# A change to a kernel

A Trainium2 kernel in Tile. Each change is traced through the code before it is run; then its result is given, and at the end why.

## The inputs

From the reference program:

~~~python
D_MODEL = 2048
BATCH = 1
SEQ = 256
DEPTH = 1
LRU_WIDTH = D_MODEL
LRU_HEADS = 16
LRU_HEAD_DIM = LRU_WIDTH // LRU_HEADS
CONV_W = 4
LRU_C = 8.0
HEAD_DIM = 128
N_Q_HEADS = 16
N_KV_HEADS = 4
GQA_GROUP = N_Q_HEADS // N_KV_HEADS
WINDOW = 128
ATTN_WIDTH = N_Q_HEADS * HEAD_DIM
KV_WIDTH = N_KV_HEADS * HEAD_DIM
N_BRANCHES = 2
C_IN = 2 * LRU_WIDTH + ATTN_WIDTH + 2 * KV_WIDTH + N_BRANCHES * D_MODEL
SPLITS = tuple(np.cumsum([LRU_WIDTH, LRU_WIDTH, ATTN_WIDTH, KV_WIDTH, KV_WIDTH]).tolist())
FFN_HIDDEN = int(math.ceil(8 * D_MODEL / 3 / 256) * 256)
N_MOD = 6
EPS = 1e-6
kernel_name = "hybrid_rglru_swa_sink_adaln_block"
_drawn_inputs = setup_inputs
def setup_inputs(seed: int = 0) -> dict:
    key = jax.random.key(seed)
    ks = jax.random.split(key, 24)
    f32 = jnp.float32
    def nrm(k, shape, scale):
        return jax.random.normal(k, shape, f32) * scale
    a0 = jax.random.uniform(ks[11], (DEPTH, LRU_WIDTH), f32, 0.9, 0.999)
    p0 = a0 ** (1.0 / LRU_C)
    lru_lambda = jnp.log(p0) - jnp.log1p(-p0)
    return {
        "x": nrm(ks[0], (BATCH, SEQ, D_MODEL), 1.0),
        "c": nrm(ks[1], (BATCH, D_MODEL), 1.0),
        "ada_w": nrm(ks[2], (DEPTH, D_MODEL, N_MOD * D_MODEL), D_MODEL ** -0.5),
        "ada_b": nrm(ks[3], (DEPTH, N_MOD * D_MODEL), 0.01),
        "norm1_g": 1.0 + nrm(ks[4], (DEPTH, D_MODEL), 0.02),
        "w_in": nrm(ks[5], (DEPTH, D_MODEL, C_IN), D_MODEL ** -0.5),
        "b_in": nrm(ks[6], (DEPTH, C_IN), 0.01),
        "conv_w": nrm(ks[7], (DEPTH, CONV_W, LRU_WIDTH), CONV_W ** -0.5),
        "conv_b": nrm(ks[8], (DEPTH, LRU_WIDTH), 0.01),
        "lru_wa": nrm(ks[9], (DEPTH, LRU_HEADS, LRU_HEAD_DIM, LRU_HEAD_DIM), LRU_HEAD_DIM ** -0.5),
        "lru_ba": nrm(ks[10], (DEPTH, LRU_WIDTH), 0.01),
        "lru_wx": nrm(ks[12], (DEPTH, LRU_HEADS, LRU_HEAD_DIM, LRU_HEAD_DIM), LRU_HEAD_DIM ** -0.5),
        "lru_bx": nrm(ks[13], (DEPTH, LRU_WIDTH), 0.01),
        "lru_lambda": lru_lambda,
        "sinks": nrm(ks[14], (DEPTH, N_Q_HEADS), 0.5),
        "w_lru_out": nrm(ks[15], (DEPTH, LRU_WIDTH, D_MODEL), LRU_WIDTH ** -0.5),
        "w_attn_out": nrm(ks[16], (DEPTH, ATTN_WIDTH, D_MODEL), ATTN_WIDTH ** -0.5),
        "w_o": nrm(ks[17], (DEPTH, D_MODEL, D_MODEL), D_MODEL ** -0.5),
        "norm2_g": 1.0 + nrm(ks[18], (DEPTH, D_MODEL), 0.02),
        "w_ffn_in": nrm(ks[19], (DEPTH, D_MODEL, 2 * FFN_HIDDEN), D_MODEL ** -0.5),
        "w_ffn_out": nrm(ks[20], (DEPTH, FFN_HIDDEN, D_MODEL), FFN_HIDDEN ** -0.5),
        "final_g": 1.0 + nrm(ks[21], (D_MODEL,), 0.02),
    }
def setup_inputs(seed=0):
    import zlib
    import numpy as np
    out = dict(_drawn_inputs(seed))
    spreads = {}
    factors = {'ada_b': 2.782,
     'norm1_g': 4.259,
     'b_in': 4.816,
     'conv_b': 5.821,
     'lru_ba': 40.35,
     'lru_bx': 27.97,
     'sinks': 7.97,
     'norm2_g': 4.583,
     'final_g': 7.701}
    for name, (base, spread) in spreads.items():
        noise = np.random.default_rng([zlib.crc32(name.encode()), seed]).standard_normal(out[name].shape)
        drawn = base * np.exp(spread * noise) if base else spread * noise
        out[name] = __import__('jax').numpy.asarray(drawn.astype(out[name].dtype))
    for name, factor in factors.items():
        out[name] = (out[name] * factor).astype(out[name].dtype)
    return out
~~~

## The kernel

This version passes the check below. Parts that the changes do not touch are left out, as marked.

~~~python
import math
from contextlib import ExitStack
import concourse.bass as bass
import concourse.tile as tile
from concourse import mybir
from concourse.masks import make_identity
from concourse._compat import with_exitstack
F32 = mybir.dt.float32
F32R = mybir.dt.float32r
AF = mybir.ActivationFunctionType
ALU = mybir.AluOpType
AX = mybir.AxisListType
PSUM = bass.MemoryType.PSUM
P = 128
D = 2048
S = 256
NK = D // P
# ... lines 18 to 22 left out
CH = 1024
# ... lines 24 to 26 left out
V_CB = V_CW + 64
V_BA, V_BX, V_LAM = V_CB + 16, V_CB + 32, V_CB + 48
V_ADA = V_CB + 64
V_SINK = V_ADA + 96
# ... lines 31 to 38 stand in the diff
N_PIECES, N_F, K_FIRST = 3, 4, 2
H_0 = 2.0
H_US = 0.07
AHEAD_T = 2.5
SLACK = (2.0, 2.0, 3.0)
LATE = 1.0
# ... lines 45 to 47 left out
SEVEN = tuple(range(6, 36, 4))
SEVEN_1, SLAB_7 = (4, 6, 10, 12), 1
SLAB_G = 4
# ... lines 51 to 57 stand in the diff
    ctx: ExitStack, tc, vecs, x_t, x_r, ada_k, ada_t, w_in, bv_row, bm_row, lru_w, w_lru, w_att, w_o,
    w_f1, w_f2a, w_f2d, w_f2b, w_f2c, fg_row, out,
):
    nc = tc.nc
# ... lines 62 to 68 stand in the diff
    used = {"b4": 0, "m": 0}
    room = {"b4": N_B4 - 1, "m": 4}
    def free(b4=0, m=0):
        used["b4"] -= b4
        used["m"] -= m
    def b4(name, dt=F32, shape=(4, S)):
# ... lines 75 to 82 stand in the diff
        return ps.tile([P, 2, S], F32, tag="bank", name=name)
    def mtile(name):
        used["m"] += 1
# ... lines 86 to 88 left out
    def rows(t):
        return slice(t * P, (t + 1) * P)
    def early_root():
        nc.scalar.activation(sp.tile([P, 1], F32, tag="st", name="early"), eps_t, AF.Sqrt)
    vec = const.tile([P, NV], F32, name="vec")
    nc.sync.dma_start(vec, vecs)
    def load_x(name):
        ts = []
        for q in range(4):
            t = b4(f"{name}{q}")
            nc.sync.dma_start(t, x_t[:, 4 * q:4 * q + 4, :])
            ts.append(t)
        return ts
# ... lines 102 to 111 left out
    def keep_warm(n, of_w=False):
        warm = in_rows_of(wtile("warm")) if of_w else mtile("warm")
        for _ in range(n):
            nc.tensor.matmul(warm[:, 0:P], lhsT=ones, rhs=ones, start=True, stop=True)
        free(m=0 if of_w else 1)
    keep_warm(N_WARM[0])
# ... lines 118 to 126 stand in the diff
            crow_of(i).rearrange("p (j n) -> p j n", n=P), ident.unsqueeze(1).broadcast_to([P, 4, P]),
            cact[:, 4 * i:4 * i + 4].unsqueeze(2).broadcast_to([P, 4, P]), op=ALU.mult,
        )
        c_ps.append(mtile(f"c_ps{i}"))
# ... lines 131 to 140 left out
    def c_rows(a, b):
        for i in range(a, b):
            nc.vector.tensor_copy(crow_of(i), c_ps[i])
            free(m=1)
# ... lines 145 to 159 left out
    clock = {"pe": 0.0, "dve": 0.0, "act": 0.0, "dma": 0.0, "slack": SLACK[0]}
    def charge(dve=0.0, act=0.0):
        clock["dve"] = max(clock["dve"], clock["pe"]) + dve
        clock["act"] = max(clock["act"], clock["pe"]) + act
    def load_time(cols):
        clock["dma"] = max(clock["dma"], clock["pe"]) + cols * T_DMA
        return clock["dma"] + 2
    posts = []
    streams = []
    sides = []
    def run_posts():
        for g in list(posts):
            try:
                charge(*next(g))
            except StopIteration:
                posts.remove(g)
    class Side:
        def __init__(self, gen, most=1):
            self.gen, self.most = gen, most
            self.cost = next(gen)
        def fits(self):
            c = self.cost
            return all(n == 0 or used[k] + n <= room[k] for k, n in zip(("b4", "m"), c[2:4])) and (len(c) < 5 or c[4]())
        def advance(self, force=False):
            if self.cost is None or not (force or self.fits()):
                return False
            charge(*self.cost[:2])
            self.cost = next(self.gen, None)
            return True
        def finish_to(self, there):
            while not there():
                assert self.advance(True)
        def finish(self, meanwhile):
            while self.cost is not None:
                if not self.advance():
                    clock["pe"] += 1
                    meanwhile()
    def run_sides(end):
        for s in sides:
            for _ in range(s.most):
                if s.cost is None:
                    break
                if max(clock["dve"], clock["pe"]) + s.cost[0] > end + clock["slack"]:
# ... lines 203 to 205 left out
                if max(clock["act"], clock["pe"]) + s.cost[1] > end + clock["slack"] or not s.advance():
                    break
    class Item:
        def __init__(self, src, cols, mm, post=None, keep=False, weight=1, used=None, before=()):
            self.src, self.cols, self.mm, self.post, self.keep, self.weight = src, cols, mm, post, keep, weight
            self.used, self.before = slice(*(used or (0, cols))), list(before)
            self.sums = None
    items = []
    live = {}
    at = {"fill": 0, "add": 0, "load": 0, "made": 0, "hi": 0, "lo": 0}
# ... lines 216 to 221 left out
    def do_load(i):
        src, cols = items[i].src, items[i].cols
# ... lines 224 to 226 left out
        raw = wp.tile([P, CH], F32, tag="raw", name=f"raw{i}", bufs=AHEAD - 1)
        cs = items[i].used
        nc.sync.dma_start(raw[:, cs], src)
        live[i] = [raw, None, None, load_time(cs.stop - cs.start)]
# ... lines 231 to 237 left out
    def do_hi(i):
# ... lines 239 to 241 left out
        else:
            hi = wp.tile([P, CH], F32R, tag="hi", name=f"hi{i}", bufs=N_HI)
        nc.scalar.copy(hi[:, cs], live[i][0][:, cs])
        clock["act"] = max(clock["act"], live[i][3])
        charge(0, (cs.stop - cs.start) * T_ACT)
        live[i][1], live[i][3] = hi, clock["act"]
    def do_lo(i):
        cs, keep = items[i].used, items[i].keep
        if keep:
            lo = b4(f"lo{i}", F32R, (CH,))
        else:
            lo = wp.tile([P, CH], F32R, tag="lo", name=f"lo{i}", bufs=N_LO)
        raw, hi = live[i][0], live[i][1]
        nc.vector.tensor_tensor(lo[:, cs], raw[:, cs], f32(hi[:, cs]), op=ALU.subtract)
        clock["dve"] = max(clock["dve"], live[i][3])
        charge((cs.stop - cs.start) * T_DVE, 0)
        live[i][2], live[i][3] = lo, clock["dve"]
    def upto(what, fn, n):
        while at[what] < min(n, len(items)):
            fn(at[what])
            at[what] += 1
    def step(i):
        it = items[i]
        if not items[min(i + N_LO, len(items)) - 1].keep:
            run_posts()
        upto("load", do_load, i + AHEAD)
        upto("made", do_made, i + N_MADE)
        upto("hi", do_hi, i + N_HI)
        upto("lo", do_lo, i + N_LO)
        if items[min(i + N_LO, len(items)) - 1].keep:
# ... lines 272 to 276 left out
        for h in streams:
            h.fetch()
        _, hi, lo, t = live.pop(i)
        clock["pe"] = max(clock["pe"], t)
        end = clock["pe"] + it.cols * T_PE * it.weight
        it.mm(hi, lo)
        run_sides(end)
        clock["pe"] = end
        if it.post is not None:
            posts.append(it.post())
# ... lines 287 to 293 left out
    def add_slab(slab, name, act, k0, k1, post, in_rows=False, before=None, late=0):
        banks = []
        def products(a, b):
            def go(hi, lo):
                if a == k0 + late and before is not None:
                    before()
                if a == k0:
                    banks.extend(wtile(f"{name}_{k0}_{i}") for i in range(2))
# ... lines 302 to 304 left out
                for kt, f in parts:
# ... lines 306 to 308 left out
                    if in_rows:
                        w = (hi[:, c0:c0 + 512], lo[:, c0:c0 + 512])
                        mm3(banks[f].rearrange("p j n -> p (j n)"), (ah[:, rows(f)], al[:, rows(f)]), w, first, last)
# ... lines 312 to 315 left out
        for a in range(k0, k1, 2):
            b = min(a + 2, k1)
            items.append(Item(
# ... lines 319 to 321 left out
    def seven(loads, block, by_k, act, bank, begin, end, post=None):
        got = {}
        where = {(k, n): (k, n * 512) if by_k else (n, k * 512) for k in range(2) for n in range(2)}
        def products(*jobs):
            def go(hi, lo):
                for a, c0, to in jobs:
                    shared = to in "pqru"
                    w = [h[:, c0:c0 + 512] for h in (hi, lo)]
                    mm3(bank(to), act(a), w, begin and shared, end and shared)
            return go
        def fill():
            x = got["x"] = bp.tile([P, CH], F32, tag="b4", name="wx")
            for j in range(2):
                nc.gpsimd.dma_start(x[:, j * 512:(j + 1) * 512], block(0, 1))
        def add():
            for j in range(2):
                nc.gpsimd.dma_start(got["x"][:, j * 512:(j + 1) * 512], block(j, j), accum_op=ALU.add)
        def first(i):
            return got["x"], 0
        def second(i):
            def raw(*kn):
                l, c0 = where[kn]
                return live[i - 3 + l][0][:, c0:c0 + 512]
            y = bp.tile([P, CH], F32, tag="b4", name="wy")
            nc.vector.tensor_tensor(y[:, 0:512], got["x"][:, 0:512], raw(1, 1), op=ALU.add)
            nc.vector.tensor_tensor(y[:, 512:], y[:, 0:512], raw(1, 0), op=ALU.add)
            return y, 1.3
        plain = ((0, (0, 0), "p"), (1, (1, 0), "00"), (6, (1, 1), "01"))
        for l in range(2):
            jobs = [(a, where[kn][1], to) for a, kn, to in plain if where[kn][0] == l]
            cs = [where[kn][1] for _, kn, _ in plain if where[kn][0] == l]
            used = (min(cs), max(cs) + 512)
            items.append(Item(
                loads[l][:, slice(*used)], CH, products(*jobs), weight=0.25 * len(jobs), used=used,
            ))
        items.append(Item(first, CH, products((3, 0, "r"), (5, 512, "u")), weight=0.5))
        items[-1].sums = fill, add
        items.append(Item(second, CH, products((4, 0, "q"), (2, 512, "10")), post, weight=0.5))
    def sums_of(to, a11, a12, a21, a22):
        s1, s2, s3, s4 = (to[:, i, :] for i in range(SUMS))
        nc.vector.tensor_tensor(s1, a21, a22, op=ALU.subtract)
        nc.vector.tensor_tensor(s3, a11, a21, op=ALU.subtract)
# ... lines 364 to 414 stand in the diff
                cols_done.add((m, kt))
    h = h_tiles("h")
    def hact(kt):
# ... lines 418 to 424 stand in the diff
    def x_norm(kt, n):
        x = xT[kt // 4][:, kt % 4:kt % 4 + n, :]
        nc.vector.tensor_tensor(x, x, rx.unsqueeze(1).broadcast_to([P, n, S]), op=ALU.mult)
        normed.update(range(kt, kt + n))
    hx = {}
    def h_f32(kt):
        tj = hx[kt] = sp.tile([P, S], F32, tag="t2", name=f"hx{kt}")
        nc.scalar.activation(
            tj, xT[kt // 4][:, kt % 4, :], AF.Identity, bias=modc[:, 0, kt:kt + 1], scale=modc[:, 1, kt:kt + 1],
# ... lines 434 to 437 left out
    def modulated():
        for kt in range(2):
# ... lines 440 to 448 left out
        for kt in range(2, NK):
# ... lines 450 to 458 left out
        free(b4=4)
# ... lines 460 to 463 left out
    def start_post(i, s, last):
        def post(banks):
# ... lines 466 to 474 left out
            if i == 0 and s == SL_V:
                free(b4=1)
            if not last:
                return
            if s != SL_V:
                for j in range(4):
                    for t in range(2):
                        nc.tensor.transpose(banks[j // 2][:, j % 2, rows(t)], a[:, t, j * P:(j + 1) * P], ident)
                for j in range(4):
                    v = V_BIN + 4 * s + j
                    nc.scalar.activation(acc[s][:, j, :], banks[j // 2][:, j % 2, :], AF.Identity, bias=vec[:, v:v + 1])
                yield 0, 1.7
            ready.add(s)
        return post
    def piece_ready(i):
# ... lines 490 to 496 stand in the diff
    def load_bias():
        bvb.append(b4("bvb", F32, (512,)))
        nc.sync.dma_start(bvb[0], bv_row.partition_broadcast(P))
    class First:
# ... lines 501 to 508 left out
        def products(self, kt, n):
            if kt == 0:
                self.banks.append([
                    wtile(f"w{n}_{i}") if n < 2 else mtile(f"w{n}_{i}").rearrange("p (j n) -> p j n", n=S)
                    for i in range(2)
                ])
            for t in range(2):
                nc.tensor.matmul(
                    in_rows_of(self.banks[n][t]), lhsT=hx[kt][:, rows(t)], rhs=self.w[kt, n],
                    start=kt == 0, stop=kt == K_FIRST - 1, skip_group_check=True,
                )
            if n % 2:
                free(b4=1)
        def post(self, n):
            for _ in start_post(0, self.slabs[n], False)(self.banks[n]):
                pass
            if n > 1:
                free(m=2)
    def cuts():
        ends, t = [[0] * len(START)], 0.0
        for i in range(N_PIECES):
            row = []
            for n, k0 in enumerate(ends[-1]):
                k1 = K_FIRST if i == 0 and n < N_F else k0 + 1
                while not (i == 0 and n < N_F) and k1 < NK and k1 + 1 <= H_0 + H_US * (t + (k1 - k0) * T_PE * 512):
# ... lines 534 to 536 left out
                row.append(k1)
            ends.append(row)
# ... lines 539 to 546 left out
                piece_ready(i) if s == START[0] else load_bias if (i, s) == (0, SL_K) else None,
            )
    gate_d = {m: dp.tile([NK, P], F32, name=f"gate_d{m}") for m in (2, 5)}
    def ada_to(*ms):
# ... lines 551 to 557 stand in the diff
        nc.tensor.transpose(ps[0:NK, 0:P], modc[:, m, :], ident)
        row = sp.tile([P, S], F32, tag="t2", name=f"g{m}_row")
        nc.scalar.copy(row[0:NK, 0:P], ps[0:NK, 0:P])
        free(m=1)
# ... lines 562 to 566 left out
    def decay(_):
        lam = vec[:, V_LAM:V_LAM + NK]
# ... lines 569 to 575 left out
        nc.scalar.activation(z_, z_, AF.Exp, scale=-1.0)
# ... lines 577 to 592 left out
        nc.vector.tensor_scalar(psp, psp, 8.0, None, op0=ALU.mult)
        ready.add("decay")
    y_hi, y_lo = {}, {}
    def lru(g):
        yield 0, 0, 4, 0, lambda: {SL_U + g, SL_LG + g, "decay"} <= ready
        u, gate = acc[SL_U + g], acc[SL_LG + g]
        lw = b4(f"lw{g}", F32, (2, 4, P))
        uc, r, ig = b4(f"uc{g}"), b4(f"r{g}"), b4(f"ig{g}")
        nc.sync.dma_start(lw, lru_w[g])
        for j in range(4):
            yield 1.3, 0
            h = 4 * g + j
            cw = lambda k: vec[:, V_CW + 16 * k + h:V_CW + 16 * k + h + 1]
            nc.vector.tensor_scalar(
                uc[:, j, :], u[:, j, :], cw(3), vec[:, V_CB + h:V_CB + h + 1], op0=ALU.mult, op1=ALU.add
            )
            for k in range(3):
                d = 3 - k
                nc.vector.scalar_tensor_tensor(
                    uc[:, j, d:], u[:, j, :S - d], cw(k), uc[:, j, d:], op0=ALU.mult, op1=ALU.add
                )
        waiting = []
        def sigmoids():
            for ps, dst, i, vb in waiting:
                for j in range(2):
                    h = 4 * g + 2 * i + j
                    nc.scalar.activation(dst[:, 2 * i + j, :], ps[:, j, :], AF.Sigmoid, bias=vec[:, vb + h:vb + h + 1])
            waiting.clear()
            free(m=2)
        for i in range(2):
# ... lines 623 to 625 left out
            for w, dst, vb in ((0, r, V_BA), (1, ig, V_BX)):
                ps = mtile(f"lr{g}{w}{i}").rearrange("p (j n) -> p j n", n=S)
                for j in range(2):
                    nc.tensor.matmul(
                        ps[:, j, :], lhsT=lw[:, w, 2 * i + j, :], rhs=uc[:, 2 * i + j, :],
                        start=j == 0, stop=True, skip_group_check=True,
                    )
                waiting.append((ps, dst, i, vb))
        free(b4=1)
# ... lines 635 to 639 left out
        for j in range(4):
# ... lines 641 to 643 left out
            nc.scalar.activation(a[:, j, :], r[:, j, :], AF.Exp, scale=nsp[:, h:h + 1])
            nc.scalar.activation(r[:, j, :], r[:, j, :], AF.Tanh, scale=psp[:, h:h + 1])
# ... lines 646 to 659 left out
        free(b4=5)
# ... lines 661 to 666 left out
        free(b4=1)
        y_hi[g], y_lo[g] = yh, yl
    masks = []
    def make_mask():
        mask = sp.tile([P, 256], F32, tag="rx", name="mask", bufs=1)
        masks.append(mask)
# ... lines 673 to 681 left out
    at_hi, at_lo = {}, {}
    def attention(g):
# ... lines 684 to 687 left out
        sink = vec[:, V_SINK + 4 * g:V_SINK + 4 * g + 4]
        for blk in range(2):
# ... lines 690 to 694 left out
            for i in range(4 // per):
# ... lines 696 to 701 left out
                pss.append(ps)
            yield 0.6 * (blk + 1), 0
            if blk == 1:
                used["b4"] -= 1
            sc = b4(f"sc{g}{blk}", F32, (4, nkeys))
            free(m=blk + 1)
# ... lines 708 to 723 left out
            for j in range(4):
                nc.scalar.activation(sc[:, j, :], sc[:, j, :], AF.Exp, bias=nm[:, j:j + 1], accum_out=den[:, j:j + 1])
# ... lines 726 to 732 left out
            for kb in range(blk + 1):
# ... lines 734 to 736 left out
                pts.append(pt)
            yield 0, 0.55 * (blk + 1)
            for kb in range(blk + 1):
                pT = sp.tile([P, 512], F32, tag="t2", name=f"pT{g}{blk}{kb}")
                nc.scalar.copy(pT, pts[kb])
                pTs.append(pT)
            free(m=blk + 1)
# ... lines 744 to 748 left out
            dst = slice(blk * P, (blk + 1) * P)
            yield 0, 0.55
            nc.scalar.copy(oh[:, :, dst], pov)
            yield 0.6, 0
            nc.vector.tensor_tensor(ol[:, :, dst], pov, f32(oh[:, :, dst]), op=ALU.subtract)
            free(m=1)
        free(b4=2)
        at_hi[g], at_lo[g] = oh, ol
    def mixers(todo):
        for f, g in todo:
# ... lines 759 to 761 left out
    def load_gate_bias(s):
        def before():
            bias[s] = sp.tile([P, 512], F32, tag="bm", name=f"bm{s}", bufs=1)
            nc.sync.dma_start(bias[s], bm_row[(s - SL_GL) * 512:(s - SL_GL + 1) * 512].partition_broadcast(P))
        return before
    def gate_post(s, i, to):
        def post(banks):
            dst, b = b4(f"gate{s}", F32, (2, 512)), bias.pop(s)
            for t in range(2):
                nc.vector.tensor_tensor(dst[:, t, :], in_rows_of(banks[t]), b, op=ALU.add)
            yield 1.4, 0
            nc.scalar.activation(dst, dst, AF.Sigmoid)
            to[i] = dst
# ... lines 775 to 778 left out
            nc.vector.tensor_tensor(g[:, t, :], in_rows_of(banks[t]), g[:, t, :], op=ALU.mult)
    def lru_post(s):
        def post(banks):
# ... lines 782 to 790 stand in the diff
    def turned(rows_, name):
        pts = [mtile(f"{name}{i}").rearrange("p (j n) -> p j n", n=S) for i in range(2)]
        for j in range(4):
            for t in range(2):
                nc.tensor.transpose(pts[j // 2][:, j % 2, rows(t)], rows_[:, t, j * P:(j + 1) * P], ident)
        return pts
    def parts_of(pts, hi, lo):
# ... lines 798 to 802 left out
        free(m=2)
        yield 1.4, 0
    def att_post(s):
        def post(banks):
# ... lines 807 to 816 left out
            free(b4=2)
# ... lines 818 to 820 left out
    def of(his, los, until=None):
        def act(kt):
            g = kt // 4
            while until is not None and g not in los:
                assert until(g), (used, [x.cost for x in mix])
            while until is None and g not in los:
# ... lines 827 to 832 left out
    aact = of(at_hi, at_lo, lambda g: force(g))
# ... lines 834 to 838 left out
    def first_gate():
        gate_rows(2)
        for h in range(2):
            g1.append(b4(f"g1{h}", F32, (CH,)))
# ... lines 843 to 845 left out
    x1d = dp.tile([S, D], F32, name="x1d")
    xr, x1T, pts = [], {}, {}
    ss2 = const.tile([P, 2, 4], F32, name="ss2")
    def load_rows(s):
        def before():
            xr.append(b4(f"xr{s}", F32, (2, 512)))
            nc.sync.dma_start(xr[s], x_r[:, s * 512:(s + 1) * 512].rearrange("(t p) n -> p t n", p=P))
            if s == 3:
                ada_to(3, 4)
        return before
    def keep_rows(s):
        nc.sync.dma_start(x1d[:, s * 512:(s + 1) * 512].rearrange("(t p) n -> p t n", p=P), xr[s])
    def g1_of(s):
        return g1[s // 2][:, s % 2 * 512:(s % 2 + 1) * 512]
    def o_post(s):
        def post(banks):
# ... lines 862 to 872 left out
            for t in range(2):
                nc.scalar.activation(y[:, t, :], xr[s][:, t, :], AF.Square, accum_out=ss2[:, t, s:s + 1])
            keep_rows(s)
            free(b4=1)
# ... lines 877 to 881 left out
    def hold_sides():
        clock["slack"] = -1e9
        return 0, 0
    items[-2].before.append(hold_sides)
    def turn(p, of_w=False):
        pt = wtile(f"pt{p}") if of_w else mtile(f"pt{p}").rearrange("p (j n) -> p j n", n=S)
        for j in range(2):
            for t in range(2):
                c = (2 * p + j) % 4 * P
                nc.tensor.transpose(pt[:, j, rows(t)], xr[p // 2][:, t, c:c + P], ident)
        pts[p] = (pt, 0 if of_w else 1)
    def turned_copy(p, eng):
        pt, m = pts.pop(p)
        x1T[p] = b4(f"x1T{p}", F32, (2, S))
        eng(x1T[p], pt)
        free(m=m)
    h2, h_sum = {}, {}
    def second_norm(banks):
        sides[:] = [ada]
        clock["slack"] = SLACK[1]
        hh = h2["parts"] = h_tiles("h2_")
# ... lines 903 to 905 left out
        for t in range(2):
            nc.vector.tensor_tensor(y[:, t, :], in_rows_of(banks[t]), g1_of(3), op=ALU.mult)
            nc.vector.tensor_tensor(xr[3][:, t, :], xr[3][:, t, :], y[:, t, :], op=ALU.add)
            nc.scalar.activation(y[:, t, :], xr[3][:, t, :], AF.Square, accum_out=ss2[:, t, 3:4])
# ... lines 910 to 916 left out
        nc.scalar.activation(sr, sr, AF.Sqrt, bias=eps_t, scale=1.0 / D)
# ... lines 918 to 920 left out
        r2, diag = b4("r2")[:, 0, :], y[:, 0, 0:S]
        nc.vector.tensor_scalar(diag[:, rows(0)], ident, sr[:, 0:1], None, op0=ALU.mult)
        nc.scalar.activation(diag[:, rows(1)], ident, AF.Copy, scale=sr[:, 1:2])
# ... lines 924 to 927 left out
        def scaled(p, r):
            if p in pts:
                (pt, m), x1T[p] = pts.pop(p), b4(f"x1T{p}", F32, (2, S))
            else:
                pt, m = x1T[p], 0
            for j in range(2):
                nc.vector.scalar_tensor_tensor(
                    x1T[p][:, j, :], pt[:, j, :], modc[:, 4, 2 * p + j:2 * p + j + 1], r, op0=ALU.mult, op1=ALU.mult
                )
            free(m=m)
        def high(p):
            for j in range(2):
                kt = 2 * p + j
                nc.scalar.activation(hh[kt][0], x1T[p][:, j, :], AF.Identity, bias=modc[:, 3, kt:kt + 1])
        def low(p):
            for j in range(2):
                kt = 2 * p + j
                nc.vector.scalar_tensor_tensor(
                    hh[kt][1], x1T[p][:, j, :], modc[:, 3, kt:kt + 1], f32(hh[kt][0]),
                    op0=ALU.add, op1=ALU.subtract,
                )
        def rest():
# ... lines 950 to 957 left out
            for k in SEVEN_1:
                x = x1T[k // 2]
                for j in range(2):
                    nc.scalar.activation(x[:, j, :], x[:, j, :], AF.Identity, bias=modc[:, 3, k + j:k + j + 1])
                yield 0, 1.0
                hs = sp.tile([P, 512], F32, tag="t2", name=f"hs{k}").rearrange("p (i n) -> p i n", n=P)
                sums_of(hs, x[:, 0, rows(0)], x[:, 1, rows(0)], x[:, 0, rows(1)], x[:, 1, rows(1)])
# ... lines 965 to 980 left out
        posts.append(rest())
    f_hi, f_lo, f_sum, silu = {}, {}, {}, {}
    def h2act(kt):
        return h2["parts"][kt]
# ... lines 985 to 991 left out
    def up_f_post(s):
        def post(banks):
            sg = silu.pop(s)
# ... lines 995 to 998 left out
            pts = turned(sg, f"ft{s}_")
            yield 0, 0
            yield from f_parts(s, pts)
        return post
    def f_parts(s, pts):
        seven_ = [j for j in range(2) if 4 * s + 2 * j in SEVEN]
        if not seven_:
            fh, fl = b4(f"fh{s}", F32R), b4(f"fl{s}", F32R)
            yield from parts_of(pts, fh, fl)
            f_hi[s], f_lo[s] = fh, fl
            return
        plain_ = [j for j in range(2) if j not in seven_]
        if plain_:
            fc = b4(f"fc{s}", F32R, (2, 2, S))
            nc.scalar.copy(fc[:, 0], pts[plain_[0]])
        for j in seven_:
            fs = f_sum[4 * s + 2 * j] = b4(f"fs{s}{j}", F32, (8, P))
            nc.scalar.copy(fs[:, 0:2, :], pts[j][:, :, 0:P])
            nc.scalar.copy(fs[:, 2, :], pts[j][:, 1, P:])
        yield 0, 1.3
        if plain_:
            nc.vector.tensor_tensor(fc[:, 1], pts[plain_[0]], f32(fc[:, 0]), op=ALU.subtract)
            f_hi[s], f_lo[s] = fc[:, 0], fc[:, 1]
        for j in seven_:
            fs = f_sum[4 * s + 2 * j]
            sums_of(fs[:, 3:7, :], fs[:, 0, :], fs[:, 1, :], pts[j][:, 0, P:], fs[:, 2, :])
        free(m=2)
        yield 1.5, 0
    def add_pair(s):
        banks, v = {}, {}
        def bank(to):
            if to not in banks:
                banks[to] = sum_bank(f"f{to}_{s}")
            return banks[to]
        def plain(k, n):
            def go(hi, lo):
                for t in range(2):
                    for kt in (k, k + 1):
                        c0 = (kt - k) * 512
                        a = [h[:, rows(t)] for h in h2act(kt)]
                        mm3(bank(f"{t}{n}"), a, (hi[:, c0:c0 + 512], lo[:, c0:c0 + 512]), kt == 0, kt == NK - 1)
            return go
        def act(k):
            def of_a(a):
                if a > 2:
                    return [h_sum[k][:, h, a - 3, :] for h in range(2)]
                return [h[:, rows(a // 2)] for h in h2act(k + (a > 0))]
            return of_a
        def shared():
            for i in range(2):
                v[i] = b4(f"v{i}_{s}", F32, (2, 512))
            g, x = v[0], v[1]
            nc.scalar.copy(g[:, 0, :], banks["p"])
            yield 0, 0.6
            nc.vector.tensor_tensor(x[:, 0, :], banks["q"], g[:, 0, :], op=ALU.add)
            nc.vector.tensor_tensor(g[:, 1, :], banks["u"], x[:, 0, :], op=ALU.add)
            yield 1.3, 0
            nc.vector.tensor_tensor(x[:, 1, :], banks["r"], g[:, 1, :], op=ALU.subtract)
            nc.vector.tensor_tensor(x[:, 0, :], banks["r"], x[:, 0, :], op=ALU.subtract)
            yield 1.3, 0
        def gated_rows():
# ... lines 1060 to 1066 left out
            free(b4=1)
            yield 4.0, 1.4
            yield 0, 0
            pts = turned(x, f"ft{s}_")
            free(b4=1)
            yield 0, 0
            yield from f_parts(s, pts)
        start = len(items)
# ... lines 1075 to 1078 left out
        for k in [next(kinds[c]) for c in turns]:
# ... lines 1080 to 1087 left out
            for n in range(2):
                items.append(Item(loads[n], CH, plain(k, n), gated_rows if (k, n) == (others[-1], 1) else None))
        if s == SLAB_G:
            items[start + 2].before.append(all_modulations)
# ... lines 1092 to 1104 left out
    def x2_of(t, a, b):
        return fin["x2", t, a // CH][:, a % CH:(b - 1) % CH + 1]
    def g2_of(a, b):
        return fin["g2", a // CH][:, a % CH:(b - 1) % CH + 1]
    def fg_of(a, b):
        return fin["fg", a // CH][:, a % CH:(b - 1) % CH + 1]
# ... lines 1111 to 1114 left out
    def fetch(h, *what):
        def stage():
            cs = slice(h * CH, (h + 1) * CH)
            for t in what:
                if t == "fg":
                    x = fin["fg", h] = bp.tile([P, CH], F32, tag="b4", name=f"fg{h}")
                    nc.sync.dma_start(x, fg_row[cs].partition_broadcast(P))
                elif t == "g2":
                    x = fin["g2", h] = bp.tile([P, CH], F32, tag="b4", name=f"g2{h}")
                    nc.sync.dma_start(x, gate_half(5, h))
                else:
                    x = fin["x2", t, h] = bp.tile([P, CH], F32, tag="b4", name=f"x2{t}{h}")
                    nc.sync.dma_start(x, x1d[rows(t), cs])
            return 0, 0
        return stage
    def out_products(jobs, t2=(0, 1), hold=None, after=None):
        def go(hi, lo):
            if hold is not None:
# ... lines 1133 to 1148 left out
    def seven_last(k, n, src):
# ... lines 1150 to 1158 left out
        def own(to):
# ... lines 1160 to 1193 left out
        free(b4=2)
# ... lines 1195 to 1197 left out
    def add_block(t, ps, c0, cols, dst=None):
# ... lines 1199 to 1201 left out
        dst = x2 if dst is None else dst
        nc.vector.tensor_tensor(dst, y, x2, op=ALU.add)
# ... lines 1204 to 1207 left out
        nc.scalar.activation(y, x2, AF.Square, accum_out=fin["ss"][:, t, n:n + 1])
# ... lines 1209 to 1227 left out
    for n, src in ((0, w_f2a), (2, w_f2d)):
        start = len(items)
        kinds = {"7": iter(SEVEN), "-": iter(k for k in range(0, EARLY, 2) if k not in SEVEN)}
        turns = [next(kinds[c]) for c in TURNS]
        for k in turns + list(range(EARLY, NH if n == 0 else EARLY, 2)):
# ... lines 1233 to 1235 left out
            for kt in (k, k + 1):
                items.append(Item(
                    src[kt], CH, out_products([(kt, n, 0), (kt, n + 1, 512)]), blocks(0, 2) if kt == NH - 1 else None,
                ))
        end = len(items)
        if n == 0:
            items[end - 12].before.append(fetch(0, "g2", 0, 1))
        else:
            items[start + 8].before.append(fetch(0, "fg"))
            items[end - 14].before.append(fetch(1, "g2", 0, 1))
            items[end - 6].before.append(fetch(1, "fg"))
    for i, k in enumerate(range(EARLY, NH, 2)):
        items.append(Item(
            w_f2b[i], CH, out_products([(k, 2, 0), (k + 1, 2, 512)]), blocks(2, 3) if k == NH - 2 else None,
        ))
    held = []
    def root(t, ss, bias):
        r = sp.tile([P, 1], F32, tag="r3", name=f"r3{t}")
        nc.scalar.activation(r, ss, AF.Sqrt, bias=bias, scale=1.0 / D)
        return r
    def finish_first():
        for _ in residual(0, 3):
# ... lines 1258 to 1262 left out
        o, late = out[rows(0), :], x2_of(0, 1536, D)
        nc.scalar.activation(fin["x2", 0, 0], fin["x2", 0, 0], AF.Copy, scale=r)
        nc.sync.dma_start(o[:, :CH], fin["x2", 0, 0])
        nc.vector.scalar_tensor_tensor(late, late, r, fg_of(1536, D), op0=ALU.mult, op1=ALU.mult)
        nc.vector.tensor_scalar(x2_of(0, CH, 1536), x2_of(0, CH, 1536), r, None, op0=ALU.mult)
        nc.sync.dma_start(o[:, CH:], fin["x2", 0, 1])
# ... lines 1269 to 1272 left out
    def last_rows():
        for i in range(2):
            ps = fin["late", i] = wtile(f"late{i}")[:, 0, :]
            for n, (hi, lo, (kt, _, c0)) in enumerate(held):
                mm3(
                    ps, [a[:, rows(1)] for a in fact(kt)], [w[:, c0 + i * 256:c0 + (i + 1) * 256] for w in (hi, lo)],
                    n == 0, n == len(held) - 1,
                )
    def finish_last():
        ss = fin["ss"][:, 1, :]
        a, b = 1536, 1792
        y, _ = add_block(1, fin["late", 0], a, 256)
        nc.scalar.activation(y, x2_of(1, a, b), AF.Square, accum_out=ss[:, 3:4])
        z = b4("z")[:, 0, :]
        y, _ = add_block(1, fin["late", 1], b, 256, z)
        nc.scalar.activation(y, z, AF.Square, accum_out=ss[:, 4:5])
        pre = sp.tile([P, 1], F32, tag="st", name="st31")
        nc.vector.tensor_reduce(pre, ss[:, 0:4], axis=AX.X, op=ALU.add)
        nc.vector.tensor_scalar(pre, pre, 1.0 / D, EPS, op0=ALU.mult, op1=ALU.add)
        nc.vector.tensor_tensor(x2_of(1, a, b), x2_of(1, a, b), fg_of(a, b), op=ALU.mult)
        nc.vector.tensor_tensor(x2_of(1, b, D), z, fg_of(b, D), op=ALU.mult)
        r = root(1, ss[:, 4:5], pre)
        nc.vector.reciprocal(r, r)
        for i in (0, 2, 3, 1):
            cs = slice(i * 512, (i + 1) * 512)
            x2 = x2_of(1, cs.start, cs.stop)
            if i == 0:
                nc.scalar.activation(x2, x2, AF.Copy, scale=r)
            else:
                nc.vector.tensor_scalar(x2, x2, r, None, op0=ALU.mult)
            if i == 3:
                nc.sync.dma_start(out[rows(1), CH:], fin["x2", 1, 1])
            elif i < 2:
                nc.scalar.dma_start(out[rows(1), cs], x2)
    for i, k in enumerate(range(EARLY, NH, 2)):
        items.append(Item(
            w_f2c[i], CH,
            out_products([(k, 3, 0), (k + 1, 3, 512)], (0,), held, last_rows if k == NH - 2 else None), keep=True, weight=0.5,
        ))
    todo = iter([(decay, 0)] + [(f, g) for f in (lru, attention) for g in range(4)])
# ... lines 1313 to 1329 stand in the diff
    for t in range(2):
        for q in (2, 3):
            nc.tensor.matmul(
                ssc[:, t:t + 1], lhsT=sqx[q][:, 0, rows(t)], rhs=ones[:, 0:1], start=q == 2, stop=q == 3,
# ... lines 1334 to 1336 left out
    nc.scalar.activation(rc, ssc[:, 0:2], AF.Sqrt, bias=eps_t, scale=1.0 / D)
    free(m=1)
    sum_first(NK // 2, NK)
    def until(cols):
        while not cols <= cols_done:
            ada.advance(True)
    ada.advance(True)
    ada.advance(True)
    nc.vector.reciprocal(rc, rc)
    diag = sqx[0][:, 2, :]
    nc.vector.tensor_scalar(diag[:, rows(0)], ident, rc[:, 0:1], None, op0=ALU.mult)
    nc.scalar.activation(diag[:, rows(1)], ident, AF.Copy, scale=rc[:, 1:2])
    rx_ps = mtile("rx_ps")[:, 0:S]
    nc.tensor.matmul(rx_ps, lhsT=ones, rhs=diag, start=True, stop=True)
    keep_warm(N_WARM[2])
    rx = sp.tile([P, S], F32, tag="rx", name="rx", bufs=1)
    nc.scalar.copy(rx, rx_ps)
    dst = modc[:, 1, 0:1]
    nc.vector.tensor_tensor_reduce(
        out=sqx[0][:, 1, 0:P], in0=sc_ps, in1=ident, op0=ALU.mult, op1=ALU.add, scale=1.0,
        scalar=vec[:, V_ADA + NK:V_ADA + NK + 1], accum_out=dst,
    )
    nc.vector.scalar_tensor_tensor(dst, dst, 1.0, vec[:, V_N1:V_N1 + 1], op0=ALU.add, op1=ALU.mult)
# ... lines 1360 to 1362 left out
    nc.vector.scalar_tensor_tensor(x0, x0, dst, rx_ps, op0=ALU.mult, op1=ALU.mult)
    hx[0] = sp.tile([P, S], F32, tag="t2", name="hx0")
    nc.vector.tensor_scalar(hx[0], x0, modc[:, 0, 0:1], None, op0=ALU.add)
    normed.update((0, 1))
    free(b4=6, m=1)
    for n in range(N_F):
        begin.products(0, n)
    for _ in range(3):
        hmod.advance(True)
# ... lines 1372 to 1378 stand in the diff
    hmod.finish_to(lambda: 1 in h_done)
    upto("hi", do_hi, 1)
    upto("lo", do_lo, 1)
    hmod.advance(True)
    for n in range(2):
# ... lines 1384 to 1390 stand in the diff
    upto("hi", do_hi, 3)
# ... lines 1392 to 1400 stand in the diff
    run_posts()
    assert not posts
    finish_first()
    finish_last()
def _layout(i):
# ... lines 1406 to 1408 left out
    def slabs(w):
        n = w.shape[1] // 512
        return w.reshape(NK, P, n, 512).transpose(2, 1, 0, 3).reshape(n, P, NK * 512)
    def pairs(w):
        return w.reshape(-1, 2, P, 512).transpose(0, 2, 1, 3).reshape(-1, P, CH)
# ... lines 1414 to 1421 left out
    a_t = np.stack([ada_w[:, m * D:(m + 1) * D].T.reshape(NK, P, D) for m in ADA_T])
    lru = np.stack([f("lru_wa")[0], f("lru_wx")[0]]).reshape(2, 4, 4, P, P).transpose(1, 3, 0, 2, 4)
    w2 = f("w_ffn_out")[0]
    a_k = ada_w[:, D:D + P].reshape(2, NK // 2, P, P).transpose(0, 2, 1, 3)
    made = {
        "vecs": vecs, "x_t": f("x")[0].T.reshape(NK, P, S).transpose(1, 0, 2), "x_r": f("x")[0], "ada_k": a_k,
        "ada_t": a_t,
        "w_in": slabs(f("w_in")[0]), "bv_row": f("b_in")[0, 6656:7168], "bm_row": f("b_in")[0, 7168:], "lru_w": lru,
        "w_lru": slabs(f("w_lru_out")[0]), "w_att": slabs(f("w_attn_out")[0]), "w_o": slabs(f("w_o")[0]),
        "w_f1": slabs(f("w_ffn_in")[0]), "w_f2a": w2[:, :CH].reshape(NH, P, CH),
        "w_f2d": w2[:EARLY * P, CH:].reshape(EARLY, P, CH),
        "w_f2b": pairs(w2[EARLY * P:, CH:CH + 512]), "w_f2c": pairs(w2[EARLY * P:, CH + 512:]),
        "fg_row": f("final_g"),
    }
    return {k: np.ascontiguousarray(v) for k, v in made.items()}
def kernel(**inputs):
# ... lines 1438 to 1441 left out
    for name, a in _layout(inputs).items():
        arrays[f"in_{name}_dram"] = a
        args.append(
            nc.dram_tensor(f"in_{name}_dram", a.shape, mybir.dt.from_np(a.dtype), kind="ExternalInput").ap()
        )
    args.append(nc.dram_tensor("out_dram", (S, D), F32, kind="ExternalOutput").ap())
# ... lines 1448 to 1450 left out
    return r.results[0]["out_dram"].reshape(1, S, D)
~~~

## The check

Each version is built for the chip and then run in the instruction-level simulator with its race detector on. The run must end, and the outputs must be finite and agree with the reference within bounds. A version can fail by a data race, a semaphore race, a deadlock, NaN or inf, wrong values, a read of memory that it has not written, or a refusal by the build. The simulator fills memory that was never written with NaN and refuses most reads of bytes that still belong to an earlier tile. Tile gives a tile its slot at its first write; tiles of one tag take their slots in the order in which the code first writes them, while other ready work may be reordered; a deadlock over slots is found when the kernel is built. The race detector takes semaphore waits and drains, with what follows from them, as order. Queue order serves between TensorE's matmuls and transposes, except in the row-tile case below; on another engine it does not order a compute instruction's write after an earlier compute instruction's read, whatever the distance. It also counts as data races, when nothing orders them, two engines on one PSUM bank and 32-partition quadrant, reads included; two matmuls from different row tiles of one tiling mode into one bank and quadrant; and two Pool instructions in which different Q7 cores both read or both write the same 16 partitions, the cores being counted from each operand's start partition. A wait on an engine's compute instruction covers its earlier compute instructions. Most reads of SBUF or PSUM bytes last written under another tensor's name are refused, padding included.

## Change 1, to the kernel above

~~~diff
--- before.py
+++ after.py
@@ -31,8 +31,8 @@
 NV = V_SINK + 16
 SL_U, SL_LG, SL_Q, SL_K, SL_V, SL_GL, SL_GA = 0, 4, 8, 12, 13, 14, 18
 ADA_T = (0, 1, 2, 3, 4, 5)
-AHEAD, N_HI, N_LO, N_ADA, N_B4 = 6, 4, 3, 2, 25
-N_H, N_C = 8, 2
+AHEAD, N_HI, N_LO, N_ADA, N_B4 = 6, 4, 3, 2, 23
+N_H, N_C = 4, 1
 N_K = 1
 N_WARM = (6, 15, 5)
 N_WARM_2 = (2, 5)
@@ -51,7 +51,6 @@
 TURNS_1 = {1: "---7-77-"}
 TURNS = "--7-7-7-7-7-7-7-7-"
 EARLY = NH - 2 * N_HOLD
-N_SPARE = 5
 T_PE, T_DVE, T_ACT, T_DMA = 2.62 / 1024, 1.13 / 1024, 0.95 / 1024, 1.46 / 1024
 @with_exitstack
 def hybrid_layer(
@@ -62,7 +61,8 @@
     ctx.enter_context(tc.manual_schedule())
     const = ctx.enter_context(tc.tile_pool(name="const", bufs=1))
     wp = ctx.enter_context(tc.tile_pool(name="wp", bufs=1))
-    bp = ctx.enter_context(tc.tile_pool(name="bp", bufs=N_B4 + N_H + N_ADA + N_C))
+    bp = ctx.enter_context(tc.tile_pool(name="bp", bufs=N_B4))
+    dd = ctx.enter_context(tc.tile_pool(name="dd", bufs=N_H + N_ADA + N_C))
     sp = ctx.enter_context(tc.tile_pool(name="sp", bufs=2))
     ps = ctx.enter_context(tc.tile_pool(name="ps", bufs=8, space=PSUM))
     dp = ctx.enter_context(tc.tile_pool(name="dp", bufs=1, space=bass.MemoryType.DRAM))
@@ -75,8 +75,8 @@
         used["b4"] += 1
         return bp.tile([P, *shape], dt, tag="b4", name=name)
     def h_tiles(name):
-        ts = [bp.tile([P, 2, 2, S], F32R, tag="b4", name=f"{name}{i}") for i in range(N_H)]
-        return [[ts[kt // 2][:, kt % 2, i, :] for i in range(2)] for kt in range(NK)]
+        ts = [dd.tile([P, 4, 2, S], F32R, tag="b8", name=f"{name}{i}") for i in range(N_H)]
+        return [[ts[kt // 4][:, kt % 4, i, :] for i in range(2)] for kt in range(NK)]
     def sum_bank(name):
         return ps.tile([P, 512], F32, tag="bank", name=name)
     def wtile(name):
@@ -118,9 +118,9 @@
     cact = const.tile([P, NK], F32, name="cact")
     nc.scalar.activation(cact, vec[:, V_C:V_C + NK], AF.Silu)
     early_root()
-    crow = [bp.tile([P, CH], F32, tag="b4", name=f"crow{j}") for j in range(N_C)]
+    crow = dd.tile([P, D], F32, tag="b8", name="crow")
     def crow_of(i):
-        return crow[i // 2][:, i % 2 * 512:(i % 2 + 1) * 512]
+        return crow[:, i * 512:(i + 1) * 512]
     c_ps = []
     for i in range(4):
         nc.vector.tensor_tensor(
@@ -364,51 +364,36 @@
         nc.vector.tensor_tensor(s2, s1, a11, op=ALU.subtract)
         nc.vector.tensor_tensor(s4, a12, s2, op=ALU.add)
     modc = const.tile([P, 6, NK], F32, name="modc")
-    class Halves:
+    class Rows:
         def __init__(self, srcs):
-            self.srcs, self.got, self.n, self.own = srcs, [], 0, 0
-            self.spare, self.limit, self.ahead = lambda: False, len(srcs), AHEAD_T
+            self.srcs, self.got, self.n = srcs, [], 0
+            self.most, self.limit, self.ahead = N_ADA, len(srcs), AHEAD_T
         def fetch(self):
-            while self.n < min(len(self.srcs), self.limit) and clock["dma"] < clock["pe"] + self.ahead:
-                if self.own < N_ADA:
-                    t = bp.tile([P, CH], F32, tag="b4", name=f"aw{self.n}")
-                    self.own += 1
-                    kind = "own"
-                elif self.spare():
-                    t = b4(f"aw{self.n}", F32, (CH,))
-                    kind = "b4"
-                else:
-                    return
+            while self.n < self.limit and len(self.got) < self.most and clock["dma"] < clock["pe"] + self.ahead:
+                t = dd.tile([P, D], F32, tag="b8", name=f"aw{self.n}")
                 nc.sync.dma_start(t, self.srcs[self.n])
                 self.n += 1
-                self.got.append((t, kind, load_time(CH)))
+                self.got.append((t, load_time(D)))
         def here(self):
-            return bool(self.got) and self.got[0][2] < clock["pe"] + LATE
+            return bool(self.got) and self.got[0][1] < clock["pe"] + LATE
         def take(self):
-            t, kind, _ = self.got.pop(0)
-            if kind == "own":
-                self.own -= 1
-            else:
-                free(b4=1)
-            return t
+            return self.got.pop(0)[0]
     cols_done = set()
-    def ada_cols(todo, halves):
+    def ada_cols(todo, wrows):
         yield 0, 0
         for group in todo:
-            for j in range(2):
-                for m, kt in group:
-                    v = V_ADA + m * NK + kt
-                    dst = modc[:, m, kt:kt + 1]
-                    if not halves.got:
-                        halves.fetch()
-                    yield CH * T_DVE + 0.1, 0, 0, 0, halves.here
-                    r = halves.take()
-                    nc.vector.tensor_tensor_reduce(
-                        out=r, in0=r, in1=crow[j], op0=ALU.mult, op1=ALU.add, scale=1.0,
-                        scalar=dst if j else vec[:, v:v + 1], accum_out=dst,
-                    )
-                    halves.fetch()
             for m, kt in group:
+                v = V_ADA + m * NK + kt
+                dst = modc[:, m, kt:kt + 1]
+                if not wrows.got:
+                    wrows.fetch()
+                yield D * T_DVE + 0.1, 0, 0, 0, wrows.here
+                r = wrows.take()
+                nc.vector.tensor_tensor_reduce(
+                    out=r, in0=r, in1=crow, op0=ALU.mult, op1=ALU.add, scale=1.0,
+                    scalar=vec[:, v:v + 1], accum_out=dst,
+                )
+                wrows.fetch()
                 if m in (1, 4):
                     g, dst = (V_N1 if m == 1 else V_N2) + kt, modc[:, m, kt:kt + 1]
                     nc.vector.scalar_tensor_tensor(dst, dst, 1.0, vec[:, g:g + 1], op0=ALU.add, op1=ALU.mult)
@@ -418,7 +403,7 @@
         while kt not in h_done:
             if not hmod.advance() and not ada.advance():
                 clock["pe"] += 1
-                halves.fetch()
+                wrows.fetch()
         return h[kt]
     normed = set()
     h_done = set()
@@ -490,7 +475,6 @@
         def before():
             if i == N_PIECES - 1:
                 sides[:0] = mix
-                halves.spare = lambda: False
                 clock["slack"] = SLACK[2]
         return before
     bvb = []
@@ -551,7 +535,7 @@
         while not {(m, kt) for m in ms for kt in range(NK)} <= cols_done:
             if not ada.advance():
                 clock["pe"] += 1
-                halves.fetch()
+                wrows.fetch()
     def gate_rows(m):
         ada_to(m)
         ps = mtile(f"g{m}_ps")
@@ -782,9 +766,6 @@
             clock["slack"] = SLACK[1]
             if s == 3:
                 free(b4=8)
-                halves.spare = lambda: len(halves.got) - halves.own < N_SPARE and not h2 and (
-                    len(at_lo) == 4 or used["b4"] + 4 <= room["b4"]
-                )
             gated(banks, gl[s])
             yield 1.4, 0
         return post
@@ -1313,17 +1294,15 @@
     mix = [Side(mixers(todo)) for _ in range(2)]
     cols = [[(m, kt) for m in (1, 0) if m == 0 or kt >= N_K] for kt in range(NK)]
     cols += [[(m, kt), (m, kt + 1)] for m in (2, 4, 3, 5) for kt in range(0, NK, 2)]
-    halves = Halves([
-        ada_t[ADA_T.index(m), kt, :, j * CH:(j + 1) * CH] for group in cols for j in range(2) for m, kt in group
-    ])
-    ada = Side(ada_cols(cols, halves), 3)
+    wrows = Rows([ada_t[ADA_T.index(m), kt] for group in cols for m, kt in group])
+    ada = Side(ada_cols(cols, wrows), 3)
     hmod = Side(modulated(), 2)
     def fetch_to(n):
-        halves.spare, halves.limit, halves.ahead = lambda: halves.n < n, n, 1e9
-        halves.fetch()
-    fetch_to(2)
+        wrows.limit, wrows.ahead = n, 1e9
+        wrows.fetch()
+    fetch_to(1)
     begin.load(0)
-    fetch_to(6)
+    fetch_to(3)
     begin.load(1)
     sum_first(0, NK // 2)
     ssc = mtile("ssc")
@@ -1372,7 +1351,7 @@
     upto("load", do_load, 2)
     until({(0, 1), (1, 1)})
     hmod.advance(True)
-    fetch_to(10)
+    fetch_to(5)
     for n in range(N_F):
         begin.products(1, n)
     upto("load", do_load, AHEAD - 1)
@@ -1384,7 +1363,7 @@
         begin.post(n)
     upto("hi", do_hi, 2)
     until({(0, 2), (1, 2)})
-    fetch_to(14)
+    fetch_to(7)
     begin.post(2)
     hmod.finish_to(lambda: 2 in h_done)
     upto("lo", do_lo, 2)
@@ -1392,9 +1371,8 @@
     upto("lo", do_lo, 3)
     begin.post(3)
     clock.update(pe=T_START[0], dve=T_START[1], act=T_START[1])
-    halves.spare = lambda: len(halves.got) - halves.own < N_SPARE
-    halves.limit, halves.ahead = len(halves.srcs), AHEAD_T
-    streams.append(halves)
+    wrows.limit, wrows.ahead = len(wrows.srcs), AHEAD_T
+    streams.append(wrows)
     sides.extend((hmod, ada))
     for i in range(len(items)):
         step(i)
~~~

### Trace

**Step 1. Hunks in order.**
- Constants: `N_B4` 25→23, `N_H` 8→4, `N_C` 2→1; `N_ADA` stays 2. `room["b4"]` follows, 24→22.
- `N_SPARE` is removed.
- Pools: `bp` falls from `N_B4 + N_H + N_ADA + N_C` buffers to `N_B4`; a new pool `dd` has `N_H + N_ADA + N_C`.
- `h_tiles`: four tiles `[P, 4, 2, S]`, tag "b8", index `kt // 4`, `kt % 4`.
- `crow`: one tile `[P, D]` in `dd`; `crow_of` slices 512 columns.
- `Halves` becomes `Rows`: whole rows of `ada_t`, at most `N_ADA` in flight; `spare` and `own` are gone.
- `ada_cols`: one `tensor_tensor_reduce` over 2048 columns replaces two of 1024.
- Renames in `hact` and `ada_to`; the `spare` assignments disappear from `piece_ready` and `lru_post`.
- `fetch_to` arguments 2, 6, 10, 14 become 1, 3, 5, 7; `wrows` is appended to `streams`.

**Step 2. Space.** Old `bp`: 25+8+2+2 = 37 slots of 4 KiB, 148 KiB. New `bp`: 23 × 4 KiB = 92 KiB. A "b8" tile is 4·2·256·4 = 8192 bytes, and `[P, D]` in fp32 is also 8192; `dd` has 7 slots, 56 KiB. The sum is again 148 KiB, so space does not grow. What did change is that 14 of the 37 slots' worth of bytes can no longer serve tag "b4".

**Step 3. Can `Rows.take` pop an empty list under `advance(True)`?** `cols[0]` is `[(0, 0)]`, because `kt >= N_K` drops (1, 0). `cols[1]` is (1,1),(0,1), and `cols[2]` is (1,2),(0,2).

`fetch_to(1)` loads row 0. `fetch_to(3)` loads only row 1, since `len(self.got) < self.most` stops at 2. The first forced advance reaches the yield for row 0. The second takes row 0, and its closing `wrows.fetch()` loads row 2 within limit 3.

`until({(0, 1), (1, 1)})` then takes rows 1 and 2 and stops at the next yield with `got` empty. `fetch_to(5)` loads rows 3 and 4 before `until({(0, 2), (1, 2)})`, which again stops empty. `fetch_to(7)` refills with rows 5 and 6. No pop meets an empty list on the printed calls.

**Step 4. Arithmetic of the modulation column.** `in0=r` and `in1=crow` are both `[P, 2048]`, the scalar is `vec[:, v:v + 1]`, and the accumulator goes to `dst`. The two-step chain (bias, then first half's sum as scalar) becomes one sum plus bias, the same value up to rounding. All operands are fp32 in SBUF and start at partition 0. The bytes of `crow` are written by the four copies `nc.vector.tensor_copy(crow_of(i), c_ps[i])`, i·512 up to 2048, so all columns are covered. The row source `ada_t[ADA_T.index(m), kt]` is `[P, D]`, matching the tile and the order of `cols`.

**Step 5. Is `dd` enough?** `crow` holds 1 slot until the last column, `h` holds 4, and `aw` holds 2: exactly 7. A third row is fetched only after `take()`, and after the reducing instruction for the old row was issued, so that slot's release precedes it. `h2_` needs 4 and gets those of `h`, whose readers are the `w_in` products, all issued before `second_norm`. Nothing in `dd` appears to wait on later code.

**Step 6. Is `bp` enough with 23 slots?** `b4()` increments `used` but asserts nothing, and `seven`, `fetch` and others call `bp.tile` directly with tag "b4". The room check therefore does not protect the late phases, and live tiles must be counted.

`FFN_HIDDEN` = ceil(21.33)·256 = 5632, so there are 44 hidden K-tiles and 11 slabs of four. In `f_parts`, `SEVEN` = 6, 10, …, 34. Slab 0 has 4s+2j in {0, 2}, none in `SEVEN`: `fh` and `fl`, two tiles. Slab 1 has {4, 6}: `fc` for j=0 and `fs` for j=1, two tiles. Slab 5 has {20, 22}: again `fc` and `fs`. Slab 8 has {32, 34}: two. Slabs 9 and 10 have {36, 38} and {40, 42}: `fh` and `fl`, two each. That is 22 tiles, each 4 KiB: `(2, 2, S)`, `(8, P)` and `(4, S)` all come to 1024 fp32.

**Step 7. How long do those 22 live?** The output loop runs `for n, src in ((0, w_f2a), (2, w_f2d))`. Both trips use the K-tiles below `EARLY`, plain and seven. The K-tiles from `EARLY` on are used in trip n=0, then again with `w_f2b` and `w_f2c`. So at the end of trip n=0 every f tile still has a reader ahead, and 22 of 23 slots are held.

**Step 8. What else does the n=0 trip write in tag "b4"?** `items[end - 12].before.append(fetch(0, "g2", 0, 1))` allocates `g2` for half 0 and `x2` for t=0 and t=1, all by `bp.tile(..., tag="b4")`. The `x2` tiles survive to the output stores: `finish_first` and `finish_last` read them. The demand is 22 + 3 = 25 against 23, without counting the `wx` and `wy` tiles of any seven block. In the earlier version, 37 slots covered this, because those of `h2`, `crow` and `aw` had the same tag and were free by then; now they lie idle in `dd`.

**Step 9. Does the shortage merely delay?** The second allocation of the three needs a slot whose holder is an f tile. That tile's release requires matmuls of trip n=2 or later. Those need weights loaded by `do_load` with `nc.sync.dma_start(raw[:, cs], src)`. The blocked `x2` load is itself an `nc.sync.dma_start` from `fetch`, earlier in the code on the same issuing queue, under `manual_schedule`. At most the few loads already ahead by `AHEAD` = 6 are out, fewer than the 12 items left in trip n=0, so trip n=2's weights sit behind the blocked load. The matmuls wait for the weights, the weights for the load, and the load for the matmuls: a cycle.

**Step 10. Is it met even earlier?** `h_sum[k]` is read per slab in `add_pair`, beside two `v` tiles and `wx`/`wy`. Its allocation and the slabs that use it stand in left-out lines, so no count is rested on it. An earlier shortage would be of the same kind.

**Step 11. Weighing.** Rows, limits, shapes and the sum in step 4 hold. The 25 tiles simultaneously live in a 23-slot tag are certain on every schedule, since each has a later reader in the code. The build's slot assignment is expected to find the cycle before any value is computed. The forecast is a deadlock over slots of tag "b4".

Verdict before the run: it deadlocks (chance of passing: 6 in 100).

### Result

The version deadlocked.

~~~text
DeadlockException: Deadlock detected!
Tile wy_9929 (needed by I-9930, InstTensorTensor from kernel.py::346) is waiting for a slot of tag 'b4' of pool 'bp' (bufs=23); all of that tag's slots are held by fc1_7625, fc2_8007, fc3_8394, fc4_8776, fc5_9158, fc6_9540, fc7_9922, fh0_7248, fl0_7249, fs11_7627, fs21_8009, fs31_8396, fs41_8778, fs51_9160, fs61_9542, fs71_9924, hs10_7246, hs12_7333, hs4_7056, hs6_7144, wx_9722, wx_9771, wx_9879.
Tile raw471_10006 (needed by I-10007, InstDMACopy from kernel.py::229) is waiting for a slot of tag 'raw' of pool 'wp' (bufs=5); all of that tag's slots are held by raw462_9826, raw463_9853, raw466_9927, raw467_9953, raw470_9990.
If the tiles on a line above must be live at the same time, raise bufs= for their tag or give some of them another tag.
  line 1426, in kernel: with tile.TileContext(nc) as tc:
~~~

## Trying a fix

The first line says `wy` cannot get a "b4" slot: all 23 hold sixteen f tiles (slabs 0 to 7), four `hs` sums and three `wx`. The f tiles wait for the output products and the `hs` tiles likely for later slabs, so the shortage comes before the 25 tiles of step 8. `N_B4` 23, with `dd` split off, set it off: tag "b4" can no longer use the bytes that `crow` and the `aw` rows leave. The second line, five `raw` slots held, is likely the stall's consequence. A repair can put long-lived pairs into idle `dd` slots, for the space total is likely near its limit. Three slots take six f tiles of slabs 5 to 8; after `h2_`, four take slab 10, `g2` and both `x2`, which mends step 8's place too.

~~~diff
--- before.py
+++ after.py
@@ -982,8 +982,21 @@
             yield from f_parts(s, pts)
         return post
+    packed = {"fc": (5, 6), "fs": (5, 6, 7, 8)}
+    packs = {}
+    def f_tile(kind, s, dt, shape):
+        if s not in packed[kind]:
+            return b4(f"{kind}{s}", dt, shape)
+        i = packed[kind].index(s)
+        if i % 2 == 0:
+            packs[kind, i // 2] = dd.tile([P, 2, *shape], dt, tag="b8", name=f"{kind}_pack{s}")
+        return packs[kind, i // 2][:, i % 2, :, :] if len(shape) == 2 else packs[kind, i // 2][:, i % 2, :, :, :]
     def f_parts(s, pts):
         seven_ = [j for j in range(2) if 4 * s + 2 * j in SEVEN]
         if not seven_:
-            fh, fl = b4(f"fh{s}", F32R), b4(f"fl{s}", F32R)
+            if s == NH // 4 - 1:
+                both = dd.tile([P, 2, 4, S], F32R, tag="b8", name=f"fhl{s}")
+                fh, fl = both[:, 0, :, :], both[:, 1, :, :]
+            else:
+                fh, fl = b4(f"fh{s}", F32R), b4(f"fl{s}", F32R)
             yield from parts_of(pts, fh, fl)
             f_hi[s], f_lo[s] = fh, fl
@@ -991,8 +1004,8 @@
         plain_ = [j for j in range(2) if j not in seven_]
         if plain_:
-            fc = b4(f"fc{s}", F32R, (2, 2, S))
+            fc = f_tile("fc", s, F32R, (2, 2, S))
             nc.scalar.copy(fc[:, 0], pts[plain_[0]])
         for j in seven_:
-            fs = f_sum[4 * s + 2 * j] = b4(f"fs{s}{j}", F32, (8, P))
+            fs = f_sum[4 * s + 2 * j] = f_tile("fs", s, F32, (8, P))
             nc.scalar.copy(fs[:, 0:2, :], pts[j][:, :, 0:P])
             nc.scalar.copy(fs[:, 2, :], pts[j][:, 1, P:])
@@ -1094,4 +1107,8 @@
             fin[t, n] = sum_bank(f"pf{t}{n}")
         return fin[t, n]
+    def late_half(h, *key):
+        if h == 0:
+            fin[key] = dd.tile([P, D], F32, tag="b8", name="late_" + "_".join(str(k) for k in key))
+        return fin[key][:, h * CH:(h + 1) * CH]
     def fetch(h, *what):
         def stage():
@@ -1102,8 +1119,8 @@
                     nc.sync.dma_start(x, fg_row[cs].partition_broadcast(P))
                 elif t == "g2":
-                    x = fin["g2", h] = bp.tile([P, CH], F32, tag="b4", name=f"g2{h}")
+                    x = fin["g2", h] = late_half(h, "g2")
                     nc.sync.dma_start(x, gate_half(5, h))
                 else:
-                    x = fin["x2", t, h] = bp.tile([P, CH], F32, tag="b4", name=f"x2{t}{h}")
+                    x = fin["x2", t, h] = late_half(h, "x2", t)
                     nc.sync.dma_start(x, x1d[rows(t), cs])
             return 0, 0
~~~

Three packs take `dd` slots after slab 4's modulations; slab 10, `g2` and two `x2` tiles take the four of `h2_`, so seven suffice and space does not grow. In slab 10, tag "b4" then holds 14 f and 4 `hs` tiles, leaving 5 for `wx` and `wy`, as many as the passing version left. The output phase has 14 f tiles plus `fg`, leaving 8. Left-out lines on `seven_last` or on tile views are the risk; passing is likelier than not. Chance of passing: 68 in 100.

The patched version passed the check.

The run confirms that the patch cures the shortage of "b4" slots for the check; it was not run on a chip. `Rows`, the whole `crow` and both pools stay. Given up is idle room: each `x2` or `g2` tile reserves its second half before that is loaded. When the `dd` slots come free, and what `seven_last` holds, were guessed from left-out lines. The count of free slots in slab 10 before the run was too generous: `add_pair` also writes two `v` tiles in tag "b4" for a slab. The output phase writes two `fg` tiles, one for each half. The pack, slab 10 and `late_half` hunks were not tested apart.

## Why change 1 failed

Without `offset=`, and while both pools stay open, a slot serves one tag of one pool, so bytes free under another tag cannot help. A slot comes back only after its tile's last use. If those uses lie behind the instruction that waits for the slot, the wait is a cycle, and it is found when the kernel is built.

Before the change one tag held all of these tiles. Beside the eight tiles of `h2_`, 29 of its slots remained, and the tiles of `crow` and `aw` gave theirs back to it once the modulations were done.

On a chip. The build stops while the instructions are being ordered, so no program exists and nothing reaches a chip.

The trace in hindsight. The build stopped earlier than traced: in an FFN input slab, while `wy` was being formed, not at the output-phase `fetch`. Steps 2 and 6 decided it and hold: 14 of 37 slots left the tag while f tiles pile up.

Step 11's "The 25 tiles simultaneously live in a 23-slot tag" never came about: the build stopped with 16 f tiles.

Step 9's cycle through the `x2` loads was not reached, and its queue position rests partly on left-out lines. Step 10 allowed for an earlier shortage of this kind but left it uncounted, because the "b4" allocation of the `hs` tiles is not printed. The patched version does not have step 8's shortage: 14 f tiles stay in `bp`, and `g2` and both `x2` tiles go to `dd`.

To carry over. When a change splits one shared tag into separate pools, count the tiles live in each later phase against the smaller tag alone, including prefetched tiles such as `wx` that bypass the `used` counter. An unchanged byte total hides slots stranded in the other pool.
